# A change to a kernel

A Trainium2 kernel in Tile. Each change is traced through the code before it is run; then its result is given, and at the end why.

## The inputs

From the reference program:

~~~python
D_MODEL = 1024
BATCH = 1
SEQ = 512
DEPTH = 2
HEAD_DIM = 64
EPS = 1e-6
LRU_WIDTH = D_MODEL // 2
LRU_BLOCKS = 8
LRU_BLOCK = LRU_WIDTH // LRU_BLOCKS
LRU_CONV = 4
LRU_C = 8.0
SB_HEADS = 8
SB_WIDTH = SB_HEADS * HEAD_DIM
Q_BLOCK = 128
N_EVEN_SPLITS = 5
SWA_HEADS = D_MODEL // HEAD_DIM
SWA_KV_HEADS = 4
SWA_GROUP = SWA_HEADS // SWA_KV_HEADS
WINDOW = 128
D_FF = 2816
FFN_CONV = 3
N_EVEN = (DEPTH + 1) // 2
N_ODD = DEPTH // 2
N_A_LAYERS = DEPTH // 2
N_B_LAYERS = DEPTH - N_A_LAYERS
DIFF_HEADS = D_MODEL // (2 * HEAD_DIM)
DIL_GROUPS = ((128, 1), (512, 4), (2048, 16))
N_GROUPS = len(DIL_GROUPS)
DIL_HEADS = D_MODEL // HEAD_DIM
D_FF_2 = 4 * D_MODEL
ROPE_THETA = 10000.0
BLOCK = 128
LAM_STD = 0.1
_drawn_inputs = setup_inputs
def setup_inputs(seed=0):
    out = dict(first_inputs(seed))
    for name, value in second_inputs(seed + 1).items():
        if name != "x":
            out[name + "_2"] = value
    return out
def setup_inputs(seed=0):
    import zlib
    import numpy as np
    out = dict(_drawn_inputs(seed))
    spreads = {}
    factors = {'norm_mix_g': 6.274,
     'norm_ffn_g': 5.214,
     'ev_ba': 8.0,
     'ev_bx': 8.0,
     'ev_qn_g': 8.0,
     'ev_kn_g': 8.0,
     'od_qn_g': 8.0,
     'od_kn_g': 8.0,
     'od_sinks': 4.042,
     'ffn_conv_b': 6.882,
     'a_norm_2': 2.862,
     'a_q_gain_2': 5.462,
     'a_k_gain_2': 5.428,
     'a_lam_q1_2': 5.415,
     'a_lam_k1_2': 4.597,
     'a_sub_gain_2': 4.603,
     'kv_norm_2': 8.0,
     'kv_k_gain_2': 8.0,
     'b_norm_2': 8.0,
     'b_q_gain_2': 8.0,
     'm_norm_2': 2.729,
     'a_lam_q2_2': 3.791,
     'a_lam_k2_2': 2.979}
    for name, (base, spread) in spreads.items():
        noise = np.random.default_rng([zlib.crc32(name.encode()), seed]).standard_normal(out[name].shape)
        drawn = base * np.exp(spread * noise) if base else spread * noise
        out[name] = __import__('jax').numpy.asarray(drawn.astype(out[name].dtype))
    for name, factor in factors.items():
        out[name] = (out[name] * factor).astype(out[name].dtype)
    return out
~~~

## The kernel

This version passes the check below. Parts that the changes do not touch are left out, as marked.

~~~python
import heapq
import math
import numpy as np
import concourse.bass as bass
import concourse.tile as tile
from concourse import mybir
from concourse._compat import with_exitstack
F32 = mybir.dt.float32
F32R = mybir.dt.float32r
AF = mybir.ActivationFunctionType
ALU = mybir.AluOpType
AX = mybir.AxisListType
P = 128
S = 512
D = 1024
KC = 8
EPS = 1e-6
NEG = -1e30
FFN_C = 22
SC = 0.125
LAM_INIT = 0.8 - 0.6 * math.exp(-0.3 * 0)
VEC = {}
# ... lines 23 to 32 left out
NVEC = _n
ROW = {}
# ... lines 35 to 41 left out
NROW = _n
LAT = 0.15
SETS = {
# ... lines 45 to 50 left out
SET_OF = {f: k for k, (_, fs) in SETS.items() for f in fs}
class Op:
    __slots__ = ("eng", "cost", "fn", "tab", "lat", "task", "prio", "twin")
    def __init__(s, eng, cost, fn, tab=None, lat=LAT, prio=None):
        s.eng, s.cost, s.fn, s.tab, s.lat, s.prio = eng, cost, fn, tab, lat, prio
        s.twin = None
class Event:
    def __init__(s, flow):
        s.flow, s.done, s.wait = flow, False, []
    def set(s):
        if not s.done:
            s.done = True
            for t in s.wait:
                s.flow.at(s.flow.now, s.flow.step, t, None)
class Task:
    def __init__(s, gen, prio, done):
        s.gen, s.prio, s.done, s.left = gen, prio, done, 0
class Flow:
    def __init__(s, load_table):
        s.now, s.heap, s.n = 0.0, [], 0
        s.busy = dict.fromkeys("TVAGD", False)
        s.pend = {e: [] for e in "TVAGD"}
        s.free, s.waiting = {}, {}
        s.table, s.load_table = None, load_table
        s.alive = 0
    def at(s, t, fn, *a):
        s.n += 1
        heapq.heappush(s.heap, (t, s.n, fn, a))
    def event(s):
        return Event(s)
    def pool(s, name, n):
        s.free[name], s.waiting[name] = n, []
    def put(s, name, n=1):
        s.free[name] += n
        still = []
        for t, k, spare in s.waiting[name]:
            if s.free[name] >= k + spare:
                s.free[name] -= k
                s.at(s.now, s.step, t, None)
            else:
                still.append((t, k, spare))
        s.waiting[name] = still
    def spawn(s, gen, prio):
        t = Task(gen, prio, Event(s))
        s.alive += 1
        s.at(s.now, s.step, t, None)
        return t.done
    def step(s, t, _):
        while True:
# ... lines 100 to 122 left out
            for op in r + twins:
                op.task = t
                s.n += 1
                p = (P_ATT_T if op.eng == "T" and t.prio in (P_FIN, P_ATT) else t.prio) if op.prio is None else op.prio
                if op.eng == "T" and t.prio in (P_FIN, P_ATT):
                    s.at(s.now + LAG, s.push, (p, s.n, op))
                else:
# ... lines 130 to 134 left out
    def push(s, w):
        s.pend["T"].append(w)
        s.dispatch("T")
    def dispatch(s, e):
        q = s.pend[e]
        if not q or s.busy[e]:
            return
        if e == "A":
# ... lines 143 to 148 left out
        cost = op.cost
        if op.tab is not None and op.tab != s.table:
            s.table = op.tab
            s.load_table(SETS[op.tab][0])
# ... lines 153 to 157 left out
    def idle(s, e):
        s.busy[e] = False
        s.dispatch(e)
    def finish(s, op):
        t = op.task
        t.left -= 1
        if t.left == 0:
            s.step(t, None)
    def run(s):
        while s.heap:
            s.now, _, fn, a = heapq.heappop(s.heap)
            fn(*a)
        assert s.alive == 0, (s.alive, s.free, {k: len(v) for k, v in s.waiting.items()})
MORE = 2
LAG = 0.5
NA, NT, NWK, NW, NSP = 33, 14, 4, 6, 6
P_ADA, P_FETCH, NAD = 9, 9, 4
N0 = 3
CC = 7
P_LRU = 5
P_TAB = 1
NPJ, NPS, NPT, NPO = 3, 2, 2, 1
P_SOON, P_SECOND, P_LO2, P_LO, P_CRIT, P_ATT_T, P_MAIN, P_W, P_FIN, P_ATT, P_BG = 0.5, 0.7, 0.6, -1, 0, 1, 2, 3, 2.9, 5, 9
@with_exitstack
def body(ctx, tc, I, out, upto=8):
    nc = tc.nc
    T, V, A, G = nc.tensor, nc.vector, nc.scalar, nc.gpsimd
    ctx.enter_context(tc.manual_schedule())
    cp = ctx.enter_context(tc.tile_pool(name="cp", bufs=1))
    pools = {}
    for name, n in (("a", NA), ("t", NT), ("rp", 8), ("s", 24)):
        pools[name] = ctx.enter_context(tc.tile_pool(name=name, bufs=n))
    psp = ctx.enter_context(tc.tile_pool(name="ps", bufs=8, space=bass.MemoryType.PSUM))
# ... lines 191 to 195 left out
    BUFS = {"qr": 12, "ss": 4, "m0": 4, "p0": 4, "m1": 2, "p1": 2}
    def mk(pool, shape, dt=F32, tag=None):
        cnt[0] += 1
        return pools[pool].tile(list(shape), dt, tag=tag or pool, name=f"{pool}{cnt[0]}", bufs=BUFS.get(tag))
    def big(dt=F32, shape=(P, 2, S)):
        return mk("a", shape, dt)
    def tmp(n=S):
        return mk("t", (P, n))
    def small(n):
        return mk("s", (P, n))
    def bank():
        cnt[0] += 1
        return psp.tile([P, S], F32, tag="b", name=f"b{cnt[0]}")
    def const(name, shape, dt=F32):
        return cp.tile(list(shape), dt, tag=name, name=name)
    def size(ap):
        n = 1
        for d in ap.shape[1:]:
            n *= d
        return n
    def ve(n, fast=False):
        return (0.52 if fast else 1.04) * n * 1e-3 + 0.07
    def ptr(*s):
        return 0.06 * sum(not isinstance(v, float) for v in s)
    def tt(o, a, b, op, prio=None):
        return Op("V", ve(size(o)), lambda: V.tensor_tensor(o, a, b, op), prio=prio)
    def tts(o, a, b, op):
        return Op("V", 1.9e-3 * size(o) + 0.05, lambda: V.tensor_tensor(o, a, b, op))
    def stt(o, a, sc, b, op0, op1, prio=None):
        return Op("V", ve(size(o)) + ptr(sc), lambda: V.scalar_tensor_tensor(o, a, sc, b, op0, op1), prio=prio)
    def ts(o, a, s1, s2, op0, op1=None, fast=True):
        if op1 is None:
            return Op("V", ve(size(o), fast) + ptr(s1), lambda: V.tensor_scalar(o, a, s1, None, op0))
        return Op("V", ve(size(o), fast) + ptr(s1, s2), lambda: V.tensor_scalar(o, a, s1, s2, op0, op1))
    def vcopy(o, a, fast=True):
        return Op("V", ve(size(o), fast), lambda: V.tensor_copy(o, a))
    def red(o, a):
        return Op("V", ve(size(a)), lambda: V.tensor_reduce(o, a, AX.X, ALU.add))
    def recip(o, a):
        return Op("V", 6.4e-3 * size(o) + 0.07, lambda: V.reciprocal(o, a))
    def maxmask(o, a, mask, mx):
        return Op("V", ve(size(o)), lambda: V.tensor_tensor_reduce(
            out=o, in0=a, in1=mask, scale=1.0, scalar=-3e38, op0=ALU.add, op1=ALU.max, accum_out=mx))
    def act(o, a, f, bias=None, scale=1.0, accum=None, prio=None):
        kw = {}
        if bias is not None:
            kw["bias"] = bias
        if accum is not None:
            kw["accum_out"] = accum
        c = 0.83e-3 * size(o) + 0.07 + 0.09 * (not isinstance(scale, float)) + 0.09 * (accum is not None) + 0.12 * (bias is not None)
        return Op("A", c, lambda: A.activation(o, a, f, scale=scale, **kw), tab=SET_OF.get(f.name), prio=prio)
    def acopy(o, a, prio=None):
        return Op("A", 0.83e-3 * size(o) + 0.07, lambda: A.copy(o, a), prio=prio)
    def either(a, b):
        a.twin, b.twin = b, a
        return a
    def copy(o, a):
        return either(acopy(o, a), vcopy(o, a, fast=False))
    def dma(o, a, mb):
        return Op("D", mb * 2.9, lambda: nc.sync.dma_start(o, a), lat=2.2)
    def mm(cost, *args, lat=0.0):
        def go():
            for o, l, r, st, sp in args:
                T.matmul(o, l, r, start=st, stop=sp)
        return Op("T", cost, go, lat=lat)
    def tr(pairs, lat=LAT):
        def go():
            for o, a in pairs:
                T.transpose(o, a, ident)
        return Op("T", 0.109 * len(pairs), go, lat=lat)
    def fr(n):
        return n / 2400 + 0.0133
    fr_ = fr
    def f4(n):
        return max(0.222, n / 600 + 0.0133)
    def f4h(n):
        return max(0.21, n / 1200 + 0.03)
# ... lines 273 to 292 left out
    def vv(name, j=None):
        o, w = VEC[name]
        return vec[:, o : o + w] if j is None else vec[:, o + j : o + j + 1]
    def rr(name, a=0, n=None):
        o, w = ROW[name]
        n = w - a if n is None else n
        return row[:, o + a : o + a + n]
    def mod(l, s):
        return mods[l][:, s * 8 : s * 8 + 8]
    def bc(ap, n):
        return ap.unsqueeze(2).to_broadcast([P, ap.shape[1], n])
    def rep(ap, n):
        return ap.unsqueeze(1).to_broadcast([P, n, ap.shape[1]])
    class Meeting:
        def __init__(s, n):
            s.n, s.e = n, ev()
        def meet(s):
            s.n -= 1
            if s.n == 0:
                s.e.set()
            yield s.e
    class Latch:
        def __init__(s, n, then):
            s.n, s.then = n, then
        def hit(s):
            s.n -= 1
            if s.n == 0:
                s.then()
    class Unit:
        def __init__(s, key, src, shape, gain):
            s.key, s.src, s.shape, s.gain, s.at = key, src, shape, gain, len(plan)
            s.ready, s.left, s.hi, s.lo = ev(), 2, [None, None], [None, None]
        def w(s, k, cols):
            kc, m = s.shape
            h, k = divmod(k, kc // 2)
            o = k * m
            return s.hi[h][:, o + cols.start : o + cols.stop], s.lo[h][:, o + cols.start : o + cols.stop]
        def free(s):
            put("a", 4)
            put("w", 2)
    plan = []
    def plan_w(key, src, kc=8, gain=None):
        plan.append(Unit(key, src.rearrange("p k m -> p (k m)"), (kc, 2048 // kc), gain))
    def weights():
        for i, u in enumerate(plan):
            for h in range(2):
                yield ("w", 1)
                yield ("a", 3, 0 if i - taken[0] < 2 else NSP)
                spawn(load(u, h), P_W)
# ... lines 342 to 358 left out
    def take(key):
        u = plan[taken[0]]
        taken[0] += 1
        assert u.key == key, (u.key, key)
        yield u.ready
        return u
    class Fm:
        def __init__(s):
            s.n, s.hi, s.lo, s.ready = 0, [], [], []
        def grow(s):
            s.n += 1
            s.hi.append(big(F32R))
            s.lo.append(big(F32R))
            s.ready += [[ev(), ev()] for _ in range(2)]
        def h(s, k):
            return s.hi[k // 2][:, k % 2, :]
        def l(s, k):
            return s.lo[k // 2][:, k % 2, :]
        def free(s):
            put("a", 2 * s.n)
    def fm(n):
        yield ("a", n)
        x = Fm()
        for _ in range(n // 2):
            x.grow()
        return x
    HALF = (slice(0, 256), slice(256, 512))
    def mm3(ps, whi, wlo, hh, hl, first, last):
        n = size(hh)
        return mm(3 * fr(n), (ps, whi, hh, first, False), (ps, whi, hl, False, False), (ps, wlo, hh, False, last))
    kind_of = {}
    ANY = ("pj", "ps", "po")
    def getps(*kinds):
        kinds = kinds or ("pj",)
        kind = next((n for n in kinds if fl.free[n] > 0), kinds[0])
        yield (kind, 1)
        b = bank()
        kind_of[id(b)] = (kind, b)
        return b
    def putps(b):
        put(kind_of.pop(id(b))[0])
    def wt(u, k, j):
        return u.w(k, slice(j * P, (j + 1) * P))
    def proj_fm(u, j, x, ks, k0=0, sl=slice(0, S), kinds=()):
        ps = yield from getps(*kinds)
        for n, k in enumerate(ks):
            for hf in range(2):
                if sl.start < HALF[hf].stop and sl.stop > HALF[hf].start:
                    yield x.ready[k0 + k][hf]
            yield mm3(ps[:, sl], *wt(u, k, j), x.h(k0 + k)[:, sl], x.l(k0 + k)[:, sl], n == 0, n == len(ks) - 1)
        return ps
# ... lines 410 to 425 left out
    def zeros(ps, r):
        return mm(fr(S), (ps, zr, r, True, False))
    def units_k(x, u, release=False):
        yield from u.begin()
        w = yield from take(u.key)
        pss = []
        for tp in range(2):
            pss.append((yield from getps(*ANY)))
        for k in range(8):
            for tp in range(2):
                yield x.ready[k][tp]
                if k == 0:
                    yield zeros(pss[tp], x.h(0))
                for t in range(2):
                    o = pss[tp][:, t * 256 : (t + 1) * 256]
                    tok = slice((2 * tp + t) * P, (2 * tp + t + 1) * P)
                    hh, hl = x.h(k)[:, tok], x.l(k)[:, tok]
                    wh, wl = w.w(k, slice(0, 256))
                    yield mm(3 * fr(256), (o, hh, wh, False, False), (o, hh, wl, False, False), (o, hl, wh, False, k == 7 and t == 1))
            if release and k % 2:
                put("a", 2)
        w.free()
        for tp in range(2):
            spawn(u.fin(pss[tp], tp), P_FIN)
        return u.dst
    def proj_tm(u, x, tpair, kinds=()):
        ps = yield from getps(*kinds)
        for t in range(2):
            o = ps[:, t * 256 : (t + 1) * 256]
            tok = slice((2 * tpair + t) * P, (2 * tpair + t + 1) * P)
            for k in range(8):
                yield x.ready[k][tpair]
                hh, hl = x.h(k)[:, tok], x.l(k)[:, tok]
                wh, wl = u.w(k, slice(0, 256))
                yield mm(3 * fr(256), (o, hh, wh, k == 0, False), (o, hh, wl, False, False), (o, hl, wh, False, k == 7))
        return ps
    def rsqrt(y, s, w1, w2, scale=1.0):
        yield [act(w1, s, AF.Ln, bias=eps[:], scale=scale), ts(w2, s, -0.5 * scale, -0.5 * EPS, ALU.mult, ALU.add)]
        yield act(y, w1, AF.Exp, scale=-0.5)
        yield tt(w1, y, w2, ALU.mult)
        yield tt(w1, w1, y, ALU.mult)
        yield stt(y, w1, 1.5, y, ALU.add, ALU.mult)
    def xnorm(hf, xready, r, rdone):
        sl = HALF[hf]
        yield ("t", 2)
        acc, q = tmp(256), tmp(S)
        for k in range(KC):
            yield xready[k][hf]
            if k == 0:
                yield act(acc, xs[k][:, sl], AF.Square)
            else:
                qq = q[:, (k % 2) * 256 : (k % 2) * 256 + 256]
                yield act(qq, xs[k][:, sl], AF.Square)
                yield tt(acc, acc, qq, ALU.add)
        yield ("pt", 1)
        ps = bank()
        yield mm(f4(256), (ps[:, :256], ones, acc, True, True), lat=LAT)
        yield from rsqrt(r[:, sl], ps[:, :256], q[:, :256], q[:, 256:])
        put("pt")
        put("t", 2)
        rdone.set()
    def xnorm_all(xready, rdone):
        yield ("t", 3)
        acc, q = tmp(), [tmp(), tmp()]
        dst = lambda k: q[k % 2] if k else acc
        for k in range(KC):
            yield xready[k][0]
            ops = [act(dst(k), xs[k], AF.Square)]
            if k > 1:
                ops.append(tt(acc, acc, dst(k - 1), ALU.add))
            yield ops
        yield tt(acc, acc, dst(KC - 1), ALU.add)
        yield ("pt", 1)
        ps = bank()
        yield mm(f4(S), (ps, ones, acc, True, True), lat=LAT)
        yield from rsqrt(rstd, ps, q[0], q[1])
        put("pt")
        put("t", 3)
        rdone.set()
    def h_chunk(x, k, hf, r, g, sh=None):
        sl = HALF[hf]
        yield ("t", 1)
        t = tmp(256)
        hi, lo = x.h(k)[:, sl], x.l(k)[:, sl]
        yield stt(t, xs[k][:, sl], g[:, k : k + 1], r[:, sl], ALU.mult, ALU.mult)
        if sh is None:
            yield acopy(hi, t)
            yield tt(lo, t, hi.bitcast(F32), ALU.subtract, prio=P_LO2 if hf else P_LO)
        else:
            yield act(hi, t, AF.Identity, bias=sh[:, k : k + 1])
            yield stt(lo, t, sh[:, k : k + 1], hi.bitcast(F32), ALU.add, ALU.subtract, prio=P_LO2 if hf else P_LO)
        put("t")
        x.ready[k][hf].set()
    rstd = const("rstd", (P, S))
    def norm_h(x, hf, xready, g, sh=None, pre=None):
        done = ev()
        spawn(xnorm(hf, xready, rstd, done), P_SECOND if hf else P_CRIT)
        yield done
        if pre is not None:
            yield pre
        for k in range(KC):
            spawn(h_chunk(x, k, hf, rstd, g, sh), P_SECOND if hf else P_CRIT)
    class Input:
        def __init__(s, g, sh=None, pre=None, special=None):
            s.begun, s.special, s.args = ev(), special, (g, sh, pre)
            after_[0] = s
        def begin(s):
            s.xready = xr_[0]
            spawn(s.go(), P_CRIT)
        def go(s):
            s.x = yield from fm(KC)
            s.begun.set()
            if s.special is not None:
                yield from s.special(s.x, s.xready)
                return
            for hf in range(2):
                spawn(norm_h(s.x, hf, s.xready, *s.args), P_CRIT)
        def get(s):
            yield s.begun
            return s.x
    after_ = [None]
    def residual(ps, m, sl, g, done, perm=False):
        if perm:
            xv = xs[m].rearrange("p (b j r) -> p b r j", b=4, r=4)[:, sl.start // P : sl.stop // P]
            yield tt(xv, xv, ps[:, sl].rearrange("p (b r j) -> p b r j", r=4, j=32), ALU.add)
        elif g is None:
            yield tt(xs[m][:, sl], ps[:, sl], xs[m][:, sl], ALU.add)
        else:
            yield stt(xs[m][:, sl], ps[:, sl], g[:, m : m + 1], xs[m][:, sl], ALU.mult, ALU.add)
        putps(ps)
        done.set()
    def add_proj(u, x, k0, g, j0=0, nj=None, perm=False):
        kc, m = u.shape
        for j in range(m // P):
            ps = yield from proj_fm(u, j, x, range(kc), k0)
            spawn(residual(ps, j0 + j, slice(0, S), g, ev(), perm), P_FIN)
        u.free()
    def add_half(u, hf, x, k0, g, ready=None, j0=0, perm=False, kinds=()):
        kc, m = u.shape
        for j in range(m // P):
            ps = yield from proj_fm(u, j, x, range(kc), k0, HALF[hf], kinds)
            spawn(residual(ps, j0 + j, HALF[hf], g, ev() if ready is None else ready[j0 + j][hf], perm), P_CRIT)
    def add_both(us, hf, g, ready, perm=False):
        sl = slice(0, S) if hf is None else HALF[hf]
        hs = range(2) if hf is None else (hf,)
        for m0 in range(0, KC, 2):
            pss = []
            for i, (u, x, k0) in enumerate(us):
                kc = u.shape[0]
                for j in range(2):
                    if i == 0:
                        last = us[-1][1]
                        pss.append((yield from getps(*(ANY if last.n and all(last.ready[-1][h].done for h in hs) else ()))))
                    for k in range(kc):
                        for h in hs:
                            yield x.ready[k0 + k][h]
                        yield mm3(pss[j][:, sl], *wt(u, k, m0 + j), x.h(k0 + k)[:, sl], x.l(k0 + k)[:, sl],
                                  i == 0 and k == 0, i == len(us) - 1 and k == kc - 1)
            for j in range(2):
                done = ev() if ready is None else ready[m0 + j][hf]
                spawn(residual(pss[j], m0 + j, sl, g, done, perm), P_FIN if hf is None else P_CRIT)
    def add_last(us, g):
        r = xr_[0] = new_ready()
        after_[0].begin()
        for hf in range(2):
            yield from add_both(us, hf, g, r)
        for u, _, _ in us:
            u.free()
    def add_last2(wide, pair, g):
        r = xr_[0] = new_ready()
        after_[0].begin()
        for hf in range(2):
            sl = HALF[hf]
            for i, (u, x, k0, j0) in enumerate(pair):
                if hf == 0:
                    u = yield from take(u)
                    pair[i] = (u, x, k0, j0)
                nj = u.shape[1] // P
                step = nj if hf == i == 0 and wide else 2
                for ja in range(0, nj, step):
                    pss = []
                    ops = [(v, k, j0, xk + k, y) for v, y, xk in wide for k in range(v.shape[0])]
                    ops += [(u, k, 0, k0 + k, x) for k in range(u.shape[0])]
                    for n, (v, k, jj, kk, y) in enumerate(ops):
                        for j in range(step):
                            if n == 0:
                                pss.append((yield from getps(*ANY)))
                            yield y.ready[kk][hf]
                            yield mm3(pss[j][:, sl], *wt(v, k, jj + ja + j), y.h(kk)[:, sl], y.l(kk)[:, sl], n == 0, n == len(ops) - 1)
                            if n == len(ops) - 1:
                                spawn(residual(pss[j], j0 + ja + j, sl, g, r[j0 + ja + j][hf]), P_CRIT)
        for u in [v[0] for v in wide] + [v[0] for v in pair]:
            u.free()
    def new_ready():
        return [[ev(), ev()] for _ in range(KC)]
    moddone = {(l, s): ev() for l in range(2) for s in range(6)}
    ada_jobs = [(0, [2]), (0, [3, 4]), (0, [5]), (1, [0, 1]), (1, [2, 3]), (1, [4, 5])]
    def ada_half(l, s, hf, done):
        raws, got = [None] * 4, [ev() for _ in range(4)]
        def fetch():
            if l == 0:
                yield ("ad", 4)
                yield ("a", 4)
            for kq in range(4):
                if l == 1:
                    yield ("ad", 1)
                    yield ("a", 1)
                raws[kq] = big()
                yield Op("D", 1.45, lambda: nc.sync.dma_start(raws[kq], I["ada"][s - 2 if l == 0 else 4 + s, hf, kq]), lat=0.0)
                got[kq].set()
        spawn(fetch(), P_FETCH)
        if l == 0:
            for k in range(0, KC, 2):
                yield got[k // 2]
            yield from ada_rows(raws, s * 8 + hf * 4)
            put("a", 4)
            put("ad", 4)
            done.hit()
            return
        yield got[0]
        yield ("t", 1)
        acc = tmp()
        for k in range(KC):
            yield got[k // 2]
            raw = raws[k // 2][:, k % 2, :]
            if k == 0:
                yield ts(acc, raw, silu_c[:, 0:1], None, ALU.mult)
            else:
                yield stt(acc, raw, silu_c[:, k : k + 1], acc, ALU.mult, ALU.add, prio=P_ADA)
            if k % 2 == 1:
                put("a")
                put("ad")
        spawn(ada_fold(acc, s * 32 + hf * 16, done), P_FIN)
    def ada_rows(raws, o):
        yield ("pt", 1)
        ps = bank()
        yield mm(2.0, *[(ps[k % 4 * 32 : k % 4 * 32 + 32, :], silu32[:, k, :], raws[k // 2][:, k % 2, :], k < 4, k > 3) for k in range(KC)], lat=LAT)
        yield ("t", 1)
        rows = tmp()
        yield acopy(rows, ps)
        yield mm(4 * 0.222, *[(ps[:, i : i + 1], rows[:, i * P : i * P + P], one1, True, True) for i in range(4)], lat=LAT)
        put("t")
        b = VEC["ada_b0"][0] + o
        yield tt(mods[0][:, o : o + 4], ps[:, :4], vec[:, b : b + 4], ALU.add)
        put("pt")
    def ada_fold(acc, o, done):
        yield ("t", 1)
        w = tmp()
        yield Op("V", 0.6, lambda: V.transpose(w, acc))
        yield red(adap[:, o : o + 16], w.rearrange("p (b q) -> p b q", q=32))
        put("t", 2)
        done.hit()
    def ada_finish(l, segs):
        s0, n = segs[0], 8 * len(segs)
        if l == 0:
            if 4 in segs:
                yield stt(acol[0, 4], mod(0, 4), 1.0, vv("gf0"), ALU.add, ALU.mult)
            for s in segs:
                moddone[0, s].set()
            return
        late = ev()
        fl.at(fl.now + 15.0, late.set)
        yield late
        yield ("pt", 1)
        ps = bank()
        yield mm(1.0, *[(ps[:, :n], sel4[:, i, :], adap[:, s0 * 32 + i : s0 * 32 + 4 * n : 4], i == 0, i == 3) for i in range(4)], lat=LAT)
        o = VEC[f"ada_b{l}"][0] + s0 * 8
        yield tt(mods[l][:, s0 * 8 : s0 * 8 + n], ps[:, :n], vec[:, o : o + n], ALU.add)
        put("pt")
        for s in segs:
            if s in (1, 4):
                yield stt(acol[l, s], mod(l, s), 1.0, vv("gm1" if s == 1 else "gf1"), ALU.add, ALU.mult)
        for s in segs:
            moddone[l, s].set()
    def ada_bg():
        yield const_done
        halves = []
        for l, segs in ada_jobs:
            done = Latch(2 * len(segs), lambda l=l, segs=segs: spawn(ada_finish(l, segs), P_CRIT))
            halves += [(l, s, hf, done) for s in segs for hf in range(2)]
        def share():
            for l, s, hf, done in halves:
                yield from ada_half(l, s, hf, done)
        spawn(share(), P_FIN)
    class Tok:
        def __init__(s, t):
            s.t, s.ready = t, [ev(), ev()]
            s.r = [None, None]
    def fin_qk(ps, tp, dst, isq, gain, rope, dup):
        yield const_done
        yield ("t", 2)
        sq, t = tmp(), tmp()
        r, ss, w1, w2 = (mk("s", (P, 8), tag="qr") if isq else small(8)), small(8), small(8), small(8)
        v3 = lambda a: a.rearrange("p (h d) -> p h d", d=64)
        first = [act(sq, ps, AF.Square)]
        if rope is not None:
            C, Sn = rope
            yield first[0]
            ops = []
            for b in range(2):
                o = slice(4 * b, 4 * b + 4)
                ops.append(tt(v3(t)[:, o], v3(ps)[:, o], rep(C[:, 2 * tp + b, :], 4), ALU.mult))
            yield [red(ss, v3(sq))] + ops
            ops = []
            for b in range(2):
                o = slice(4 * b, 4 * b + 4)
                pr = v3(ps)[:, o].rearrange("p h (t d) -> p h t d", t=2)[:, :, ::-1, :]
                ops.append(tt(v3(sq)[:, o].rearrange("p h (t d) -> p h t d", t=2), pr,
                              Sn[:, 2 * tp + b, :].rearrange("p (t d) -> p t d", t=2).unsqueeze(1).to_broadcast([P, 4, 2, 32]), ALU.mult))
            yield ops
            putps(ps)
            yield tt(t, t, sq, ALU.add)
            yield from rsqrt(r, ss, w1, w2, scale=1.0 / 64)
            if not isq:
                yield tt(v3(t), v3(t), bc(r, 64), ALU.mult)
        elif isq:
            yield [first[0], acopy(t, ps)]
            putps(ps)
            yield red(ss, v3(sq))
            yield from rsqrt(r, ss, w1, w2, scale=1.0 / 64)
        else:
            yield [first[0], acopy(t, ps)]
            putps(ps)
            yield red(ss, v3(sq))
            yield from rsqrt(r, ss, w1, w2, scale=1.0 / 64)
            yield tt(v3(t), v3(t), bc(r, 64), ALU.mult)
        if isq:
            yield ts(r, r, SC, None, ALU.mult)
            dst.r[tp] = r
        tk = slice(tp * 256, tp * 256 + 256)
        out = copy if gain is None else (lambda o, a: act(o, a, AF.Identity, scale=gain))
        if not dup:
            yield ("pt", 1)
            pt = bank()
            yield tr([(pt[:, (c * 2 + b) * P : (c * 2 + b + 1) * P], t[:, b * 256 + c * P : b * 256 + (c + 1) * P])
                      for c in range(2) for b in range(2)])
            yield out(dst.t[:, :, tk], pt.rearrange("p (c t) -> p c t", c=2))
            put("pt")
        else:
            yield ("a", 1)
            d = big(shape=(P, 1024))
            d4 = d.rearrange("p (h u d) -> p h u d", u=2, d=64)
            yield [acopy(d4[:, :, 0], v3(t)), vcopy(d4[:, :, 1], v3(t), fast=False)]
            for c2 in range(2):
                yield ("pt", 1)
                pt = bank()
                yield tr([(pt[:, (c * 2 + b) * P : (c * 2 + b + 1) * P], d[:, (b * 4 + c2 * 2 + c) * P : (b * 4 + c2 * 2 + c + 1) * P])
                          for c in range(2) for b in range(2)])
                yield out(dst.t[c2][:, :, tk], pt.rearrange("p (c t) -> p c t", c=2))
                put("pt")
            put("a")
        put("t", 2)
        dst.ready[tp].set()
    def fin_v(ps, tp, dst):
        yield copy(dst.t[:, 2 * tp : 2 * tp + 2, :], ps.rearrange("p (t d) -> p t d", t=2))
        putps(ps)
        dst.ready[tp].set()
    class QK:
        def __init__(s, key, isq=False, gain=None, rope=None, dup=False):
            s.key, s.a = key, (isq, gain, rope, dup)
        def begin(s):
            dup = s.a[3]
            yield ("a", 2 if dup else 1)
            s.dst = Tok([big(), big()] if dup else big())
        def fin(s, ps, tp):
            return fin_qk(ps, tp, s.dst, *s.a)
    class Vu:
        def __init__(s, key):
            s.key = key
        def begin(s):
            yield ("a", 1)
            s.dst = Tok(big(shape=(P, 4, 256)))
        def fin(s, ps, tp):
            return fin_v(ps, tp, s.dst)
    def units(x, *us):
        w = {}
        for tp in range(2):
            for n, u in enumerate(us):
                if tp == 0:
                    yield from u.begin()
                    w[n] = yield from take(u.key)
                ps = yield from proj_tm(w[n], x, tp, ANY if len(us) > 1 else ())
                spawn(u.fin(ps, tp), P_FIN)
                if tp == 1:
                    w[n].free()
        return [u.dst for u in us] if len(us) > 1 else us[0].dst
    def singly(x, us):
        dst = []
        for u in us:
            dst.append((yield from units(x, u)))
        return dst
    def qk_unit(key, x, **kw):
        return units(x, QK(key, **kw))
    def v_unit(key, x):
        return units(x, Vu(key))
    def worker(jobs):
        yield ("wk", 1)
        while jobs:
            yield from jobs.pop(0)
        put("wk")
    def start_workers(jobs, n):
        for _ in range(n):
            spawn(worker(jobs), P_ATT)
    def to_fm(ot, blk, y, c0, after=None):
        yield ("pt", 1)
        pt = bank()
        yield tr([(pt[:, (c * 2 + b) * P : (c * 2 + b + 1) * P], ot[:, c, (blk + b) * P : (blk + b + 1) * P])
                  for c in range(2) for b in range(2)])
        sl = slice(blk * P, (blk + 2) * P)
        src = pt.rearrange("p (c t) -> p c t", c=2)
        yield from split(y, c0, sl, src)
        put("pt")
        for c in range(2):
            y.ready[c0 + c][blk // 2].set()
        if after is not None:
            after()
    def split(y, c0, sl, src):
        hi, lo = y.hi[c0 // 2][:, :, sl], y.lo[c0 // 2][:, :, sl]
        yield copy(hi, src)
        yield tt(lo, src, hi.bitcast(F32), ALU.subtract)
    def four_heads(mms, mk_, nk, mx, den, negm, pv, oput, r8=None, norm=None):
        yield ("t", 4)
        yield ("ps", 2)
        pss = [bank(), bank()]
        yield [mm(c, *a, lat=LAT) for c, a in mms(pss)]
        e = [tmp(), tmp()]
        sl = lambda i: slice((i // 2) * 256, (i // 2) * 256 + nk)
        yield [maxmask(e[i % 2][:, sl(i)], pss[i % 2][:, sl(i)], mk_, mx[:, i : i + 1]) for i in (0, 2, 1, 3)]
        put("ps", 2)
        yield from negm()
        yield [act(e[i % 2][:, sl(i)], e[i % 2][:, sl(i)], AF.Exp, bias=mx[:, i : i + 1], scale=SC if r8 is None else r8[:, i : i + 1],
                   accum=den[:, i : i + 1]) for i in range(4)]
        if norm is not None:
            yield from norm()
            yield [either(ts(e[i % 2][:, sl(i)], e[i % 2][:, sl(i)], den[:, i : i + 1], None, ALU.mult),
                          act(e[i % 2][:, sl(i)], e[i % 2][:, sl(i)], AF.Identity, scale=den[:, i : i + 1])) for i in (0, 2, 1, 3)]
        w = [tmp(), tmp()]
        for kb in range(nk // P):
            yield ("pt", 1)
            pt = bank()
            yield tr([(pt[:, n * P : (n + 1) * P], e[i % 2][:, (i // 2) * 256 + kb * P : (i // 2) * 256 + (kb + 1) * P])
                      for n, i in enumerate((0, 2, 1, 3))])
            yield copy(w[kb], pt)
            put("pt")
        yield ("po", 1)
        o = bank()
        nb = nk // P
        same = pv(0, 0) is None
        if same:
            yield mm(f4(256) * nb, *[(o[hp * 64 : hp * 64 + 64, :256], pv(kb, 4), w[kb][:, hp * 256 : hp * 256 + 256], kb == 0, kb == nb - 1)
                                     for kb in range(nb) for hp in range(2)], lat=LAT)
        else:
            yield mm(f4(P) * 2 * nb, *[(o[(i % 2) * 64 : (i % 2) * 64 + 64, (i // 2) * P : (i // 2 + 1) * P], pv(kb, i),
                                        w[kb][:, n * P : (n + 1) * P], kb == 0, kb == nb - 1)
                                       for c in range(2) for kb in range(nb) for n, i in ((c, 2 * c), (2 + c, 2 * c + 1))], lat=LAT)
# ... lines 881 to 883 left out
    def setup():
        G.memset(ones, 1.0 / D)
        G.memset(eps, EPS)
        G.memset(one1, 1.0)
        G.memset(silu32, 0.0)
        yield Op("D", 0.3, lambda: nc.sync.dma_start(vec, I["vec"]), lat=2.2)
        yield act(silu_c, vv("c"), AF.Silu)
        yield vcopy(silu32[:, :, 0:1], silu_c.unsqueeze(2))
        yield ts(zr, ones, 0.0, None, ALU.mult)
    const_done, decay_done = ev(), []
    def consts():
        for t_, n_, c in ((ident, "ident", 0.2), (sel4, "sel4", 0.8), (row, "row", 1.7), (mstrict, "mstrict", 0.2), (mcaus, "mcaus", 0.7),
                          (mband, "mband", 0.4), (mband_a, "mband_a", 0.4), (mdil, "mdil", 0.4)):
            yield Op("D", c, lambda t_=t_, n_=n_: nc.sync.dma_start(t_, I[n_]), lat=2.2 if n_ == "row" else 0.0)
        yield tt(gk0, vv("evq"), vv("evk"), ALU.mult)
        yield tt(gk1, vv("odq"), vv("odk"), ALU.mult)
        const_done.set()
# ... lines 901 to 965 left out
    def first_w(k, dst, ready):
        raw = big(shape=(P, 768))
        yield Op("D", 1.1, lambda: nc.sync.dma_start(raw, I["evfirst"][k]), lat=2.2)
        yield acopy(dst[0], raw)
        yield tt(dst[1], raw, dst[0].bitcast(F32), ALU.subtract)
        put("a")
        ready.set()
    def layer0_in():
        xl = new_ready()
        def after(e, gen):
            yield e
            yield from gen
        ready = spawn(setup(), P_CRIT)
        def load_x(i):
            yield Op("D", 1.45, lambda: nc.sync.dma_start(xt[:, 2 * i : 2 * i + 2, :], I["x"][:, 2 * i : 2 * i + 2, :]), lat=2.2)
            for k in (2 * i, 2 * i + 1):
                for hf in range(2):
                    xl[k][hf].set()
# ... lines 984 to 1010 left out
        for k in range(KC):
# ... lines 1012 to 1017 left out
            for m in range(3):
                ws = slice(m * 256, m * 256 + 256)
                for b in range(4):
                    tok = slice(b * P, b * P + P)
                    o = pss[2 * m + b // 2][:, (b % 2) * 256 : (b % 2) * 256 + 256]
                    hh, hl = x.h(k)[:, tok], x.l(k)[:, tok]
                    yield mm(3 * fr_(256), (o, hh, hi[:, ws], False, False), (o, hh, lo[:, ws], False, False), (o, hl, hi[:, ws], False, k == KC - 1 and b % 2 == 1))
            put("a", 2)
            put("fw")
# ... lines 1027 to 1035 left out
        def gelu(ps, c):
            yield ("t", 1)
            ges[c] = tmp()
            yield act(ges[c], ps, AF.Gelu_apprx_tanh)
            putps(ps)
            gready[c].set()
# ... lines 1042 to 1131 left out
        def heads(hh, q, k, v, y):
            fin = Latch(4, lambda: put("a", 3))
            def end(c, hf):
                y.ready[c][hf].set()
                fin.hit()
            done = [[Latch(2, lambda c=c, hf=hf: end(c, hf)) for hf in range(2)] for c in range(2)]
            for qb in range(4):
                for c in range(2):
                    jobs.append(sb_job(q, k, v, y, qb, c, done))
            start_workers(jobs, NWK)
        ys = []
        def pairs(i):
            u = yield from take(("evin", i))
            pss = []
            for j in range(2):
                pss.append((yield from proj_fm(u, j, x, range(8))))
            u.free()
            return pss
# ... lines 1150 to 1173 left out
    def out_quarters(key, ys, made=None, g=None, pre=None, perm=False, order=(0, 1, 2, 3)):
# ... lines 1175 to 1177 left out
        for n in (0, 2):
            us = []
            for i in order[n : n + 2]:
                u = yield from take((key, i))
                if made is not None and made[i] is not None:
                    yield made[i]
                us.append((u, ys[i], 0))
# ... lines 1185 to 1220 left out
            def then(i, pss):
                spawn(fin(pss[0], pss[1], cs[i], mids[cs[i] // 8]), P_FIN)
# ... lines 1223 to 1230 left out
        def down(p):
            for i in range(4):
                u = yield from take(("dn8", l, p, i))
                yield from add_proj(u, mids[p], 0, g, 2 * i)
            mids[p].free()
# ... lines 1236 to 1256 left out
        def fin(ps, c, mid):
            k = c % 8
            yield ("t", 2)
            t, q = tmp(), tmp()
            yield act(t, ps, AF.Relu)
            putps(ps)
            yield act(q, t, AF.Square)
            yield vcopy(mid.h(k), q)
            yield tt(mid.l(k), q, mid.h(k).bitcast(F32), ALU.subtract)
            put("t", 2)
            for hf in range(2):
                mid.ready[k][hf].set()
# ... lines 1269 to 1273 left out
            def then(i, pss):
                for j in range(2):
                    spawn(fin(pss[j], 2 * cs[i] + j, mids[cs[i] // 4]), P_FIN)
# ... lines 1277 to 1284 left out
        def down(p):
            for i in range(4):
                u = yield from take(("md", l, p, i))
                yield from add_proj(u, mids[p], 0, None, 2 * i)
            mids[p].free()
# ... lines 1290 to 1321 left out
            def mms(pss):
                for i in (0, 2, 1, 3):
                    hp = (i % 2) * 64
                    o0 = (i // 2) * 256
                    yield f4h(nk), [(pss[i % 2][:, o0 : o0 + nk], q.t[hp : hp + 64, i // 2, n * P : (n + 1) * P],
                                    kt[hp : hp + 64, g % 2, k0 : k0 + nk], True, True)]
            def negm():
                yield stt(mx, mx, -1.0, r8, ALU.mult, ALU.mult)
                yield tt(mx, mx, nsink[:, 4 * g : 4 * g + 4], ALU.min)
                yield tt(es, mx, rr("sink", 4 * g, 4), ALU.add)
                yield act(es, es, AF.Exp)
            def norm():
                yield tt(den, den, es, ALU.add)
                yield recip(den, den)
            def oput(o):
                yield from split(y, 0, slice(n * P, (n + 1) * P), o[:, :256].rearrange("p (c t) -> p c t", c=2))
# ... lines 1338 to 1342 left out
            def end():
                put("a")
                kvl.hit()
            fin = Latch(2, end)
            def half(i):
                for c in range(2):
                    y.ready[c][i].set()
                fin.hit()
# ... lines 1351 to 1417 left out
        def heads(u, q, k, v):
            fin = Latch(2, lambda: put("a", 3 if u == 3 else 1))
            ss = [mk("s", (P, 4), tag="ss") for _ in range(2)]
            normed = [ev(), ev()]
            done = [Latch(4, lambda i=i: spawn(norm(q, i, ss[i], normed[i]), P_ATT)) for i in range(2)]
            spawn(end(u, q, k, v, normed, fin), P_ATT)
            for qb in range(4):
                for hd in range(2):
                    jobs.append(job(q, k, v, qb, hd, ss, done))
            start_workers(jobs, NWK)
        def norm(q, hf, ss, normed):
            w1, w2, r = small(4), small(4), small(4)
            yield from rsqrt(r, ss, w1, w2, scale=1.0 / P)
            for i in range(4):
                o = q.t[:, i % 2, (2 * hf + i // 2) * P : (2 * hf + i // 2 + 1) * P]
                yield stt(o, o, r[:, i : i + 1], sg, ALU.mult, ALU.mult)
            normed.set()
        def end(u, q, k, v, normed, fin):
            if u == 3:
                ys[u] = yield from fm(2)
                made[u].set()
            else:
                yield normed[0]
                yield normed[1]
                ys[u].grow()
                made[u].set()
            for i in range(2):
                yield normed[i]
                spawn(to_fm(q.t, 2 * i, ys[u], 0, fin.hit), P_ATT)
# ... lines 1447 to 1469 left out
    def in3(x, xready):
        nd = [ev(), ev()]
        for hf in range(2):
            spawn(xnorm(hf, xready, rstd, nd[hf]), P_SECOND if hf else P_CRIT)
        for k in range(KC):
            for hf in range(2):
                spawn(h_perm(x, k, "p (b r j) -> p b r j", nd, hf, hf + 1), P_SECOND if hf else P_CRIT)
        yield from ()
    def layer3(x, tabs):
        pre0 = []
        jobs = []
        def job(mms_, mask, nk, m, d, n, r8, pv, ot, ready, done):
            for e in ready:
                yield e
            mx, den = m[:, n * 4 : n * 4 + 4], d[:, n * 4 : n * 4 + 4]
            rs = r8()
            def negm():
                yield stt(mx, mx, -1.0, rs, ALU.mult, ALU.mult)
            def oput(o):
                yield copy(ot[:, :, n * P : (n + 1) * P], o[:, :256].rearrange("p (c t) -> p c t", c=2))
            yield from four_heads(mms_, mask, nk, mx, den, negm, pv, oput, rs)
            done.hit()
# ... lines 1492 to 1496 left out
                def mms(pss, n=n, nk=nk, ks=ks):
                    for i in (0, 2, 1, 3):
                        hp, c, o_ = (i % 2) * 64, i // 2, (i // 2) * 256
                        yield f4h(nk), [(pss[i % 2][:, o_ : o_ + nk], q.t[hp : hp + 64, c, n * P : (n + 1) * P], k.t[hp : hp + 64, c, ks : ks + nk], True, True)]
# ... lines 1501 to 1504 left out
        def group12(t1, t2, o1, m1, d1, fin):
            done = Latch(4, lambda: (put("a", 3), fin.set()))
            for n in range(4):
                def mms(pss, n=n):
                    sl = slice(n * P, (n + 1) * P)
                    for i in (0, 2, 1, 3):
                        hp, c, o_ = (i % 2) * 64, i // 2, (i // 2) * 256
                        yield 2 * f4h(P), [(pss[i % 2][:, o_ + j * P : o_ + (j + 1) * P], t[0].t[hp : hp + 64, c, sl], t[1].t[hp : hp + 64, c, sl], True, True)
                                     for j, t in enumerate((t1, t2))]
                rd = [t.ready[n // 2] for t in t1 + t2]
                jobs.append(job12(mms, m1, d1, n, t1[0], t2[0], lambda kb, i, n=n: (t1, t2)[kb][2].t[:, n, i * 64 : i * 64 + 64], o1, rd, done))
            start_workers(jobs, NWK)
        def job12(mms_, m, d, n, q1, q2, pv, ot, ready, done):
            for e in ready:
                yield e
            mx, den = m[:, n * 4 : n * 4 + 4], d[:, n * 4 : n * 4 + 4]
            def negm():
                yield ts(mx, mx, -SC, None, ALU.mult)
            def oput(o):
                yield copy(ot[:, :, n * P : (n + 1) * P], o[:, :256].rearrange("p (c t) -> p c t", c=2))
            yield from four_heads(mms_, mdil, 256, mx, den, negm, pv, oput, None)
            done.hit()
        def both(a, b):
            def go():
                yield a
                yield b
            return spawn(go(), P_ATT)
        def regroup(src, tag, e, done):
            yield e
            dst = mk("s", (P, 32), tag=tag)
            v = lambda t, i, j: t[32 * i : 32 * i + 32, :].rearrange("p (u n) -> p u n", u=2)[:, :, 4 * j : 4 * j + 4]
            for b in range(4):
                yield [(acopy if r_ % 2 else vcopy)(v(dst, b, r_), v(src, r_, b)) for r_ in range(4)]
            done.append(dst)
# ... lines 1539 to 1559 left out
        def join(o0, o1, y, c, fin):
            yield ("t", 1)
            ta = tmp()
            yield tts(ta.rearrange("p (b j r) -> p b r j", b=4, r=4), o0[:, c].rearrange("p (b r j) -> p b r j", b=4, r=4),
                     o1[:, c].rearrange("p (r b j) -> p b r j", b=4, r=4), ALU.add)
            yield acopy(y.h(c), ta)
            yield tt(y.l(c), ta, y.h(c).bitcast(F32), ALU.subtract)
            put("t")
            for hf in range(2):
                y.ready[c][hf].set()
            fin.hit()
# ... lines 1571 to 1584 left out
        def unit(g, hq, kind):
            if kind == "v":
                return Vu(nat(g, hq, kind))
            return QK(nat(g, hq, kind), isq=(kind == "q" and g == 0), rope=tabs[g, kind])
        x2 = Fm()
        def second():
            for k in range(0, KC, 2):
                yield ("a", 2)
                x2.grow()
                for kk in (k, k + 1):
                    spawn(h_perm(x2, kk, "p (r b j) -> p b r j", []), P_FIN)
# ... lines 1596 to 1614 left out
        for hq in range(4):
            o0, md0, p0, e0 = pre0[hq]
            t = []
            for g in (1, 2):
                for e in tab1 + tab2 * (g - 1):
                    yield e
                k = yield from (units_k if g == 1 and hq == 0 else units)(x, unit(g, hq, "k"))
                q = yield from units(x, unit(g, hq, "q"))
                v = yield from units(x, unit(g, hq, "v"))
# ... lines 1624 to 1632 left out
    def tabs0(tabs):
        for kind, src in (("k", "kk"), ("q", "bq")):
            d = []
            yield from rope_tab(1, rr(src, 0, 64), d)
            tabs[0, kind] = d
    def tab12(tabs, g, kind):
        d = []
        yield from rope_tab(2, rr("kk" if kind == "k" else "bq", g * 64, 64), d)
        tabs[g, kind] = d
# ... lines 1642 to 1645 left out
    def plan_ffn(l):
        up = lambda a, b: [plan_w(("gu", l, c), I["gu"][l, c]) for c in range(a, b)]
        up(0, 9)
        for p in range(2):
            for i in range(4):
                plan_w(("dn8", l, p, i), I["dn8"][l, p, i])
            up(9 + 8 * p, 17 if p == 0 else 22)
        plan_w(("dn2", l, 0), I["dn2"][l, 0], 2)
        for i in range(2):
            plan_w(("dn4", l, i), I["dn4"][l, i], 4)
    def plan_mlp(l):
        up = lambda a, b: [plan_w(("mu", l, c), I["mu"][l, c]) for c in range(a, b)]
        up(0, 5)
        for p in range(3):
            for i in range(4):
                plan_w(("md", l, p, i), I["md"][l, p, i])
            up(4 * p + 5, min(4 * p + 9, 16))
        for h in range(2):
            for i in range(2):
                plan_w(("md4", l, h, i), I["md4"][l, h, i], 4)
# ... lines 1666 to 1677 left out
    def plan3(g, hq):
        plan_w(("kvw", g * 4 + hq), I["kvw"][g * 4 + hq], gain=vv("kvn"))
        plan_w(("bwq", g * 4 + hq), I["bwq"][g * 4 + hq], gain=vv("bn"))
        plan_w(("kvw", 12 + g * 4 + hq), I["kvw"][12 + g * 4 + hq], gain=vv("kvn"))
# ... lines 1682 to 1689 left out
    def store(k, hf):
        yield xr_[0][k][hf]
        yield Op("D", 0.4, lambda: nc.sync.dma_start(out[:, k, HALF[hf]], xs[k][:, HALF[hf]]), lat=2.0)
    class Output:
        def begin(s):
            for hf in range(2):
                for k in range(KC):
                    spawn(store(k, hf), P_MAIN)
# ... lines 1698 to 1703 left out
        def following(n, *a, **kw):
            after_[0] = Output()
            return Input(*a, **kw) if upto > n else None
# ... lines 1707 to 1742 left out
def units(w):
    k, m = w.shape
    return np.ascontiguousarray(w.reshape(k // P, P, m // 256, 256).transpose(2, 1, 0, 3))
def kunits(w, kc):
    k, m = w.shape
    return np.ascontiguousarray(w.reshape(k // (P * kc), kc, P, m).transpose(0, 2, 1, 3))
def m512(w):
    return np.ascontiguousarray(w.reshape(4, P, 2, 512).transpose(2, 1, 0, 3))
def cols(v):
    return v.reshape(-1, P).T
def prep(i):
# ... lines 1754 to 1756 left out
    vecs = {
# ... lines 1758 to 1760 left out
        "evq": np.tile(f["ev_qn_g"][0], 2)[:, None], "evk": np.tile(f["ev_kn_g"][0], 2)[:, None],
        "odq": np.tile(f["od_qn_g"][0], 2)[:, None], "odk": np.tile(f["od_kn_g"][0], 2)[:, None],
# ... lines 1763 to 1834 left out
def kernel(**inputs):
# ... lines 1836 to 1840 left out
    I = {}
    for n, v in arrays.items():
        I[n] = nc.dram_tensor(f"in_{n}_dram", v.shape, mybir.dt.from_np(v.dtype), kind="ExternalInput").ap()
    out = nc.dram_tensor("out_0_dram", (P, KC, S), F32, kind="ExternalOutput").ap()
# ... lines 1845 to 1850 left out
~~~

## The check

Each version is built for the chip and then run in the instruction-level simulator with its race detector on. The run must end, and the outputs must be finite and agree with the reference within bounds. A version can fail by a data race, a semaphore race, a deadlock, NaN or inf, wrong values, a read of memory that it has not written, or a refusal by the build. The simulator fills memory that was never written with NaN and refuses most reads of bytes that still belong to an earlier tile. Tile gives a tile its slot at its first write; tiles of one tag take their slots in the order in which the code first writes them, while other ready work may be reordered; a deadlock over slots is found when the kernel is built.

## Change 1, to the kernel above

~~~diff
--- before.py
+++ after.py
@@ -623,18 +623,18 @@
     def ada_half(l, s, hf, done):
         raws, got = [None] * 4, [ev() for _ in range(4)]
         def fetch():
-            if l == 0:
+            if l == 0 and s < 5:
                 yield ("ad", 4)
                 yield ("a", 4)
             for kq in range(4):
-                if l == 1:
+                if l == 1 or s == 5:
                     yield ("ad", 1)
                     yield ("a", 1)
                 raws[kq] = big()
                 yield Op("D", 1.45, lambda: nc.sync.dma_start(raws[kq], I["ada"][s - 2 if l == 0 else 4 + s, hf, kq]), lat=0.0)
                 got[kq].set()
         spawn(fetch(), P_FETCH)
-        if l == 0:
+        if l == 0 and s < 5:
             for k in range(0, KC, 2):
                 yield got[k // 2]
             yield from ada_rows(raws, s * 8 + hf * 4)
@@ -677,7 +677,7 @@
         done.hit()
     def ada_finish(l, segs):
         s0, n = segs[0], 8 * len(segs)
-        if l == 0:
+        if l == 0 and segs != [5]:
             if 4 in segs:
                 yield stt(acol[0, 4], mod(0, 4), 1.0, vv("gf0"), ALU.add, ALU.mult)
             for s in segs:
~~~

### Trace

1. Hunks in order.
- Hunk 1a (`fetch`): job (0, [5]) now takes `("ad", 1)` and `("a", 1)` per `kq` instead of 4 and 4 up front. Same four `big()` tiles, same DMA.
- Hunk 1b: segment 5 of layer 0 skips `ada_rows` and takes the VectorE path: `acc` (tag "t"), `ada_fold`, writes to `adap` at `s * 32 + hf * 16`.
- Hunk 2 (`ada_finish`): `segs == [5]` at layer 0 now runs the `sel4` matmul from `adap` into a "pt" bank, then writes `mods[0][:, 40:48]`.

2. Token counts for (0, 5). Layer-0 segments are 2, 3, 4, 5; the two conditions `l == 0 and s < 5` and `l == 1 or s == 5` are complementary on them. For l = 1, s = 5 the `or` fires once. Fetch takes 4 "ad" and 4 "a"; the loop returns one of each at k = 1, 3, 5, 7. `acc` takes 1 "t", `ada_fold` takes 1 and does `put("t", 2)`. Balanced. With NAD = 4 all four fetches fit at once. `done.hit()` comes once per half, from `ada_fold`, matching `Latch(2 * len(segs))` = 2.

3. DMA index: `s - 2 if l == 0` gives 3 for (0, 5), unchanged. The lambda captures `kq` late, but `got[kq].set()` and the next trip follow only after the op is emitted, so it reads the current `kq`.

4. Do both paths read `raws` with the same meaning? `ada_rows` contracts `silu32[:, k, :]` with `raws[k // 2][:, k % 2, :]`, giving column j = Σ_p Σ_k silu[p,k]·raw[p,k,j]. The `one1` matmul puts column i·128 + m at partition m, column i of `mods[0][:, s*8 + hf*4 + i]`.
The VectorE path forms `acc[p, j]` = Σ_k raw·`silu_c[p,k]`. The Trainium skill, VectorE: DVE Perf Modes, states that the DVE transpose works on independent 32×32 blocks. So `w[32a+i, 32b+q]` = `acc[32a+q, 32b+i]`, and the reduce gives `adap[32a+i, o+b]` = the sum over quadrant a of column 32b+i, b = 0..15.
In `ada_finish`, matmul i reads columns 160+i, step 4: output column c uses `adap` column 160+4c+i, that is half c//4, b = 4(c%4)+i, weight column (c%4)·128 + 32i + i'. With `sel4[:, i, :]` summing the quadrants into partition 32i+i', this is the `ada_rows` layout. The `sel4` contents and the `I["ada"]` packing are in `prep`, left out; both layers index one array of one shape.

5. Slice bounds of the matmul: `adap[:, s0 * 32 + i : s0 * 32 + 4 * n : 4]`, s0 = 5, n = 8: 160+i to 192, 8 columns. Job (1, [4, 5]) has s0 = 4, n = 16 and ends at 128+64 = 192, so `adap` holds at least 192 columns. Halves write 160:176 and 176:192, all before the Latch fires. `ps[:, :8]` starts with `i == 0`, stops at `i == 3`, in its own bank.

6. Bias and destination: `o = VEC["ada_b0"][0] + 40`, 8 columns; the old path used `b + s*8 + hf*4` = 40 and 44, 4 each. Same ranges in `vec` and `mods[0]`. `tt` has one PSUM input and one SBUF input, legal for VectorE. `if s in (1, 4)` does not fire for 5; `moddone[0, 5].set()` follows the write.

7. New sharing of `adap[:, 160:192]`: (0, 5) and (1, 5) both write it. Could the layer-1 fold be emitted before the delayed layer-0 read? `late` holds the read 15.0 time units after the second (0, 5) fold. `share()` runs halves in sequence: after (0,5,1) come (1,0,·), (1,1,·), (1,2,·), (1,3,·), (1,4,·), ten halves writing 0:160, and only then (1,5,0). Each half needs four DMAs at cost 1.45 on the single "D" queue, 5.8 units, and the next `spawn(fetch())` starts only after the previous `ada_half` returns. Ten halves plus (1,5,0) itself take at least 63.8 units against 15. The finish runs at P_CRIT and needs one "pt" token, of which NPT = 2 are held briefly. The read is emitted well before the overwrite, and Tile tracks the WAR dependency on the tile.

8. Deadlock? `moddone[0, 5]` now arrives later. Its consumer in `ffn`/`main` is left out. The producer needs "ad", one "a" at a time, "t" and "pt", fewer "a" at once than the old `("a", 4)`. The earlier jobs return 4 "ad" before `ada_half` returns. The tiles that this producer makes (tags "a" and "t", and the bank under "pt") are still covered by tokens.

9. Precision: the new path is fp32 on VectorE plus an fp32 selector matmul, comparable to the old fp32 matmuls. No new tile shape or tag, so space is unchanged.

10. Weighing. No certain fault appears. The riskiest new access is the delayed `sel4` matmul read of `adap[:, 160:192]`, closed by the sequential `for l, s, hf, done in halves: yield from ada_half(...)`, which puts eleven halves before the overwrite. A shifted schedule exhausting slots is possible but not shown by the printed lines. The forecast is a pass.

Verdict before the run: it passes the check (chance of passing: 88 in 100).

### Result

The version passed the check. It also gave the right result on a Trainium2 chip.

## Why change 1 passed

A near version read memory that it had not written, or went out of bounds:

~~~text
RuntimeError: Attempt to read data for sbuf tensor mod0_92 (id: 23) accessed memory that's uninitialized
~~~

From that version to this one:

~~~diff
--- before.py
+++ after.py
@@ -678,5 +678,5 @@
     def ada_finish(l, segs):
         s0, n = segs[0], 8 * len(segs)
-        if l == 0:
+        if l == 0 and segs != [5]:
             if 4 in segs:
                 yield stt(acol[0, 4], mod(0, 4), 1.0, vv("gf0"), ALU.add, ALU.mult)
~~~

The change moves the writer of `mods[0][:, 40:48]`. The deciding rule comes from the check and its message: every byte of `mods[0]` that is read here needs an earlier write. Before the change, `ada_rows` wrote these columns with `tt(mods[0][:, o : o + 4], ...)` at o = 40 and 44. Segment 5 of layer 0 now skips `ada_rows`, and `ada_fold` writes only `adap[:, 160:176]` and `adap[:, 176:192]`.

The line `if l == 0 and segs != [5]:` restores the writer. Job (0, [5]) falls through to the `sel4` matmuls and to `tt(mods[l][:, s0 * 8 : s0 * 8 + n], ...)` with s0 = 5, n = 8, and only then reaches `moddone[l, s].set()`.

The near version kept `if l == 0:`, set `moddone[0, 5]` and returned with columns 40:48 unwritten. Hence the uninitialized read of `mod0_92`. The message does not name the reader; it is likely the consumer of `mod(0, 5)` in left-out lines. In the original kernel that early return was safe because `ada_rows` had written the columns before `done.hit()`.

The second risk is that job (1, [4, 5]) later rewrites `adap[:, 160:192]`. The sequential `share()` loop puts ten other halves plus that half's own fetches, 11 × 5.8 = 63.8 units, against the 15.0 delay. The correct result on the chip agrees.

The trace in hindsight. Step 6 decided it: the new path writes the same `mods[0]` columns 40:48 with the same bias, before `moddone[0, 5].set()`. Step 10 named the `adap` overwrite as the riskiest access, while the near version broke at the writer checked in step 6. The counts hold on recount: 8 columns ending at 192, and 63.8 units against 15.

Step 4 rested on the left-out `sel4` and `I["ada"]` packing, step 7 on the partly left-out `dispatch` and on "held briefly", step 8 on the unseen consumer, step 9 on the unseen dtype of `sel4`. The correct values settle the layout and precision; the completed build and run settle the slot doubt.

To carry over. When a change routes one case to another producer path, check every branch keyed on the old condition, and confirm that the final destination is still written before its ready event is set. If the new path shares a staging buffer with a later job, confirm that the read is emitted before the overwrite.
